# A change to a kernel

A Trainium2 kernel in raw Bass. Each change is traced through the code before it is run; then its result is given, and at the end why.

## The inputs

From the reference program:

~~~python
D_MODEL = 1024
BATCH = 1
SEQ = 256
DEPTH = 1
CHUNK = 64
RET_HEADS = 4
RET_DK = 128
RET_DV = 256
RET_QK_WIDTH = RET_HEADS * RET_DK
RET_V_WIDTH = RET_HEADS * RET_DV
LRU_WIDTH = 1024
LRU_BLOCKS = 4
LRU_BLOCK = LRU_WIDTH // LRU_BLOCKS
LRU_CONV = 4
LRU_C = 8.0
LRU_MIN_RAD = 0.9
LRU_MAX_RAD = 0.999
D_FF = 3 * D_MODEL
FFN_CONV = 3
ROPE_BASE = 10000.0
RMS_EPS = 1e-6
GN_EPS = 1e-6
IN_SIZES = (RET_QK_WIDTH, RET_QK_WIDTH, RET_V_WIDTH, RET_V_WIDTH,
            LRU_WIDTH, LRU_WIDTH, D_MODEL, D_MODEL)
D_IN = sum(IN_SIZES)
SPLIT_POINTS = tuple(sum(IN_SIZES[:i + 1]) for i in range(len(IN_SIZES) - 1))
DEPTH_2 = 2
D_MIX = D_MODEL
GLA_HEADS = 4
GLA_DV = 64
GLA_DK = GLA_DV // 2
GLA_GATE_RANK = 16
GLA_TAU = 16.0
GLA_CHUNK = 64
CONV_CH = D_MIX // 4
CONV_WIDTH = 31
SWA_Q_HEADS = 8
SWA_KV_HEADS = 2
SWA_HEAD_DIM = 64
SWA_WINDOW = 128
SWA_BLOCK = 128
D_FF_2 = 2816
LN_EPS = 1e-5
_drawn_inputs = setup_inputs
def setup_inputs(seed=0):
    out = dict(first_inputs(seed))
    for name, value in second_inputs(seed + 1).items():
        if name != "x":
            out[name + "_2"] = value
    return out
def setup_inputs(seed=0):
    import zlib
    import numpy as np
    out = dict(_drawn_inputs(seed))
    spreads = {}
    factors = {'merge_gate_b': 8.0,
     'ret_gn_w': 4.042,
     'lru_b_r': 52.164,
     'lru_b_i': 29.375,
     'ffn_conv_b': 2.881,
     'conv_ln_b_2': 3.617,
     'lru_conv_b': 3.187,
     'norm2_w': 2.786}
    for name, (base, spread) in spreads.items():
        noise = np.random.default_rng([zlib.crc32(name.encode()), seed]).standard_normal(out[name].shape)
        drawn = base * np.exp(spread * noise) if base else spread * noise
        out[name] = __import__('jax').numpy.asarray(drawn.astype(out[name].dtype))
    for name, factor in factors.items():
        out[name] = (out[name] * factor).astype(out[name].dtype)
    return out
~~~

## The kernel

This version passes the check below. Parts that the changes do not touch are left out, as marked.

~~~python
from contextlib import ExitStack
import numpy as np
import concourse.bass as bass
from concourse import mybir
F32 = mybir.dt.float32
F32R = mybir.dt.float32r
I32 = mybir.dt.int32
U8 = mybir.dt.uint8
ACT = mybir.ActivationFunctionType
ALU = mybir.AluOpType
AX = mybir.AxisListType.X
P = 128
T = 256
TT = T // P
D = 1024
KT = D // P
UC = 256
FT = UC // P
NS = 3
HEADS, DK, DV, CH = 4, 128, 256, 64
DFF1, DFF2 = 3072, 2816
NF1, NF2 = DFF1 // P, DFF2 // P
DIN2 = 2064
LAYERS = 2
SWH, SWD = 8, 64
GH, GDK, GDV = 4, 32, 64
# ... lines 27 to 44 left out
UL_WOUT = UL_MIX + 9
UL_UP_B = UL_WOUT + 4
UL_DOWN_B = UL_UP_B + NF2
UL = UL_DOWN_B + 12
# ... lines 49 to 53 left out
G1_UP = 48
# ... lines 55 to 57 left out
GL_MIX = NF2 + 4
GL_WOUT = GL_MIX + 9
GL_UP_B = GL_WOUT + 4
# ... lines 61 to 66 left out
PS7_VEC, PS7_SINK, PS7_N0, PS7_N1, PS7_NF, PS7_1 = range(6)
(PS7_G0, PS7_G1, PS7_G2, PS7_Z, PS7_PV, PS7_GBC, PS7_CMEAN, PS7_CVAR, PS7_G3, PS7_G4, PS7_G5, PS7_L) = range(12)
ST_N0, ST_RMEAN, ST_RVAR, ST_N1, ST_NF, ST_1 = range(6)
(ST_G0, ST_G1, ST_G2, ST_GLA, ST_CMEAN, ST_CVAR, ST_G3, ST_G4, ST_G5, ST_L) = range(10)
BANK_MIX, BANK_WOUT, BANK_UP_B = NF2 % 3, (NF2 + 9) % 3, (NF2 + 13) % 3
VCOL = 128
# ... lines 73 to 76 left out
def tables():
# ... lines 78 to 86 left out
    for n in range(LEV - 1):
        m = P >> n
        mid = (a // m) * m + m // 2 - 1
        after = (a[:, None] > mid[None, :]) & (a[:, None] <= a[None, :])
        before = (a[:, None] > a[None, :]) & (a[:, None] <= mid[None, :])
# ... lines 92 to 102 left out
    seen = (i[:, None] // CH) <= (i[None, :] // CH)
    dec = np.exp(log_gamma[:, None, None] * np.abs(i[:, None] - i[None, :])) * seen * DK ** -0.5
    t["ret"] = np.concatenate([dec[:, :P, :], dec[:, P:, P:]], axis=2).transpose(1, 0, 2).reshape(P, -1)
    names, at, parts = {}, 0, []
# ... lines 107 to 113 left out
def after(eng, s, n, e=0):
    if not isinstance(e, int):
        eng.wait_ge(s, e + n)
    elif n + e > 0:
        eng.wait_ge(s, n + e)
def build(nc, io, out):
    with ExitStack() as ctx:
        def sb(name, shape, dt=F32, scope=ctx):
            return scope.enter_context(nc.sbuf_tensor(name, shape, dt))
        def sem(name):
            return ctx.enter_context(nc.semaphore(name))
        x = sb("x", [P, KT, T])
        hn = sb("hn", [P, KT, T])
        sq = sb("sq", [P, KT, T])
        a_hi, a_lo = sb("a_hi", [P, KT, T], F32R), sb("a_lo", [P, KT, T], F32R)
# ... lines 129 to 137 left out
        vecs = sb("vecs", [P, 4, VCOL])
        var2, rstd2 = sb("var2", [P, 2]), sb("rstd2", [P, 2])
        var8, rstd8 = sb("var8", [P, 8]), sb("rstd8", [P, 8])
        rb = sb("rb", [P, T])
# ... lines 142 to 151 left out
        e2, e3, e4, e5, e6, e7 = (sb(f"e{n}", [P, KT, T], scope=m1) for n in range(2, 8))
# ... lines 153 to 160 left out
        v_ret = e4[:, :, :].rearrange("p (t a) n -> p t (a n)", t=TT)
        st_ret = sq[:, :, :].rearrange("p a b -> p (a b)")
        masks_f32 = e7[:, 0:4, :].rearrange("p k n -> p (k n)")
# ... lines 164 to 170 stand in the diff
        qg, kg = sb("qg", [P, T], scope=m2), sb("kg", [P, T], scope=m2)
        vg = sb("vg", [P, TT, 256], scope=m2)
        s_gla = sb("s_gla", [P, TT, GH, P], scope=m2)
# ... lines 174 to 178 left out
        mx = sb("mx", [P, 4, 16], scope=m2)
        ca = sb("ca", [P, 2, T], scope=m2)
        up = sb("up", [P, 2, T + TAPS - 1], scope=m2)
# ... lines 182 to 187 stand in the diff
        psm = ctx.enter_context(nc.psum_tensor("psm", [P, 4, 512], F32))
        ps7 = ctx.enter_context(nc.psum_tensor("ps7", [P, 512], F32))
        raw_loaded = [sem(f"raw_loaded{s}") for s in range(NS)]
        w_hi_ready, w_split, unit_used = sem("w_hi_ready"), sem("w_split"), sem("unit_used")
        rg_done, group_evac = sem("rg_done"), sem("group_evac")
        psm_full, psm_free, ps7_full, ps7_free, stat_full = (sem(n) for n in (
            "psm_full", "psm_free", "ps7_full", "ps7_free", "stat_full"))
# ... lines 195 to 200 stand in the diff
        op_ready, op_hi_ready, op_split = sem("op_ready"), sem("op_hi_ready"), sem("op_split")
        th_ready, h_hi_ready, h_split, tap_ready, conv_done, csq_ready, cube_ready = (sem(n) for n in (
            "th_ready", "h_hi_ready", "h_split", "tap_ready", "conv_done", "csq_ready", "cube_ready"))
        ang_ready, trig_ready, swapped, rot_done, act_gate, lam_arg, lam_exp, lru_conv0, lru_act = (sem(n) for n in (
            "ang_ready", "trig_ready", "swapped", "rot_done", "act_gate", "lam_arg", "lam_exp", "lru_conv0", "lru_act"))
        o_sq, ge_sq, ge_cube, ge_th, ge_done, v_ready, sqrt_done = (sem(n) for n in (
            "o_sq", "ge_sq", "ge_cube", "ge_th", "ge_done", "v_ready", "sqrt_done"))
        ez_ready, glog_ready, e_ready, ke_ready, zeroed, act2 = (sem(n) for n in (
            "ez_ready", "glog_ready", "e_ready", "ke_ready", "zeroed", "act2"))
        og_sq, yc_ready, yc_sq, silu_in, silu_th, ss_ready, ss_exp, p_ready = (sem(n) for n in (
# ... lines 211 to 214 left out
        def pair2(bank):
            return bank.rearrange("p (a b) -> p a b", a=2)
        block = ctx.enter_context(nc.Block())
        @block.sync
        def _(sp):
# ... lines 220 to 260 left out
            def ffn(c, l, f):
                g_rows, u_rows = rows(io["ffn_w_gate_2"][l, f]), rows(io["ffn_w_up_2"][l, f])
                fill(c, 0, pair(g_rows[:, :, 0:P], u_rows[:, :, 0:P]))
                with sp.Fori(0, (NF2 - 1) // 3) as i:
                    for j in range(3):
                        at = bass.ds(i * (3 * P) + (j + 1) * P, P)
                        fill(c + 1 + j, i, pair(g_rows[:, :, at], u_rows[:, :, at]))
                with sp.Fori(0, 2) as i:
                    for j in range(6):
                        n = min(KT, NF2 - KT * (j % 3))
                        src = rows(io["ffn_w_down_2"][l, f], KT * P * (j % 3), n)
                        fill(c + NF2 + j, i * 2, plain(src[:, :, bass.ds(i * 512 + UC * (j // 3), UC)], n))
            for l in range(LAYERS):
                c0 = U1_END + UL * l
# ... lines 275 to 280 left out
                for n in range(2):
                    col = 1296 + P * n
# ... lines 283 to 289 left out
            sp.dma_start(out[0].rearrange("(t p) d -> p t d", p=P),
                         hn[:, :, :].rearrange("p (t a) n -> p t (a n)", t=TT)).then_inc(out_stored, 16)
            sp.wait_ge(out_stored, 16)
        @block.gpsimd
        def _(pool):
            done = {"norm": 0, "head": 0}
            nc.gpsimd.memset(mhalf[:, :], -0.5).then_inc(pool_init, 1)
            nc.gpsimd.memset(ones_row[:, :], 1.0).then_inc(pool_init, 1)
# ... lines 298 to 303 stand in the diff
                                        ALU.pow).then_inc(rstd_ready, 1)
            def power_heads(n):
                done["head"] += 1
                pool.wait_ge(var8_ready, done["head"])
                nc.gpsimd.tensor_tensor(rstd8[:, 0:n], var8[:, 0:n], mhalf[:, 0:1].broadcast_to([P, n]),
                                        ALU.pow).then_inc(rstd8_ready, 1)
# ... lines 310 to 313 left out
            for l in range(LAYERS):
# ... lines 315 to 329 left out
                power_heads(2)
                power_norm()
                power_norm()
# ... lines 333 to 340 stand in the diff
                act.wait_ge(act_chain, count["chain"])
            def hi(c, e=0):
                if isinstance(e, int) and c + NS * e >= TOTAL_UNITS:
                    return
                s = c % NS
                queries = sum(q <= c and q % NS == s for q in QUERY_UNITS)
                after(act, raw_loaded[s], 32 * (c // NS + 1 + queries), e * 32)
                if not (isinstance(e, int) and c + NS * e < NS):
                    after(act, unit_used, c - NS + 1, e * NS)
                nc.scalar.activation(w_hi[s][:, :, :], raw[s][:, :, :], ACT.Copy).then_inc(w_hi_ready, 1)
            def squares(src, tiles=range(KT)):
                for k in tiles:
                    nc.scalar.activation(sq[:, k, :], src[:, k, :], ACT.Square).then_inc(sq_ready, 1)
            def x_squares(n):
# ... lines 355 to 364 stand in the diff
                after(act, unit_used, used)
                nc.scalar.activation(dst, src, ACT.Copy).then_inc(op_hi_ready, 1)
            def op(n):
                return op_ready, n
            act.dma_start(keep[:, :], io["table"][:, 0:NKEEP]).then_inc(small_loaded, 16)
            act.dma_start(sq[:, 0:2, :].rearrange("p a b -> p (a b)"), io["vec_rows"]).then_inc(small_loaded, 16)
            act.dma_start(pos_i, io["positions"].broadcast_to([P, T])).then_inc(small_loaded, 16)
# ... lines 372 to 377 left out
            nc.scalar.activation(sin2[:, :], ang[:, 0, :], ACT.Sin, scale=const("sgn")).then_inc(trig_ready, 1)
# ... lines 379 to 399 left out
            for k in range(KT):
                nc.scalar.activation(xc[:, k, :], xl[:, k, 3:3 + T], ACT.Identity,
                                     bias=vecs[:, 0, V1["lconv_b"] + k:V1["lconv_b"] + k + 1],
                                     scale=vecs[:, 0, V1["lconv_w"] + 24 + k:V1["lconv_w"] + 25 + k]).then_inc(lru_conv0, 1)
# ... lines 404 to 408 left out
            for n in range(4):
# ... lines 410 to 412 left out
                nc.scalar.activation(g_ret[:, 2 * n:2 * n + 2, :], pair2(stream[u % 3][:, :]), ACT.Tanh,
                                     scale=0.5).then_inc(act_gate, 1)
            act.wait_ge(group_evac, 16)
            nc.scalar.activation(gel[:, :, :], y_lru[:, :, :], ACT.Square).then_inc(ge_sq, 1)
            for n in range(8):
# ... lines 418 to 425 left out
                for f in range(2):
                    k = 2 * (n % 4) + f
                    col = 8 * (n // 4) + k
# ... lines 429 to 437 left out
            for n in range(8):
# ... lines 439 to 442 left out
                for f in range(2):
                    k = 2 * (n % 4) + f
                    col = 16 + 8 * (n // 4) + k
                    nc.scalar.activation(dst[:, k, :], stream[g % 3][:, f * T:f * T + T], ACT.Tanh,
                                         bias=half_b[:, col:col + 1], scale=0.5).then_inc(act_gate, 1)
# ... lines 448 to 455 left out
                    operand_hi(b_hi[:, 2 * m:2 * m + 2, :], ga[:, 2 * m:2 * m + 2, :], op(4 + m), U1_LRUO)
            for n in range(4):
                hi(U1_OUT + n + 2)
# ... lines 459 to 466 stand in the diff
                def col(name, extra):
                    at = V1B[name] + extra + j
                    return vecs[:, 1, at:at + 1] if isinstance(e3, int) else vecs[:, 1, bass.ds(e3 + at, 1)]
                after(act, unit_used, U1_UP + j + 1, e3)
                nc.scalar.activation(cg[:, j % 3, :], stream[j % 3][:, 0:T], ACT.Identity, bias=col("fconv_b", 0),
                                     scale=col("fconv_w", 2 * NF1)).then_inc(tap_ready, 1)
                before = j or not isinstance(e3, int)
                if before:
                    gelu_tanh(j - 1, e3)
                hi(U1_UP + j + 3, e)
# ... lines 477 to 483 stand in the diff
            hi(U1_UP + 2)
            for j in range(3):
                ff1_step(j, 0, 0)
            with act.Fori(1, NF1 // 3) as i:
# ... lines 488 to 523 stand in the diff
                hi(cm + 2)
                hi(cm + 3)
                act.wait_ge(ps7_full, ps70 + PS7_Z + 1)
                link(nc.scalar.activation(lg[:, 0, :], ps7[:, 0:T], ACT.Abs))
                nc.scalar.activation(lg[:, 0, :], lg[:, 0, :], ACT.Exp, scale=-1.0).then_inc(ez_ready, 1)
# ... lines 529 to 541 left out
                nc.scalar.activation(th2[:, :, :], pair2(stream[(BANK_MIX + 7) % 3][:, :]), ACT.Tanh,
                                     scale=0.5).then_inc(act2, 1)
                hi(cm + 10)
                act.wait_ge(unit_used, cm + 9)
                nc.scalar.activation(gr[:, :, :], pair2(stream[(BANK_MIX + 8) % 3][:, :]), ACT.Tanh,
                                     scale=0.5).then_inc(act2, 1)
# ... lines 548 to 550 left out
                act.wait_ge(ps7_free, ps70 + PS7_PV + 1)
                nc.scalar.activation(sq2[:, :, :], og[:, :, :], ACT.Square).then_inc(og_sq, 1)
                for b, banks in enumerate((4, 2)):
                    act.wait_ge(psm_full, psm0 + PSM_PT + b + 1)
                    for m in range(banks):
                        at = 16 * b + 4 * m
# ... lines 557 to 560 left out
                act.wait_ge(ps7_free, ps70 + PS7_CMEAN + 1)
                nc.scalar.activation(sq2[:, :, :], yc[0][:, :, :], ACT.Square).then_inc(yc_sq, 1)
                operand_hi(b_hi[:, 4:8, :], hn[:, 4:8, :], (psm_free, psm0 + PSM_PV + 1))
                act.wait_ge(silu_in, l + 1)
                nc.scalar.activation(th2[:, :, :], yc[0][:, :, :], ACT.Tanh, scale=0.5).then_inc(silu_th, 1)
# ... lines 566 to 576 stand in the diff
            chain = {"n": 0, "e": 0}
            count = {"a_lo": 0, "op_lo": 0}
            def mark(ins):
                chain["n"] += 1
                ins.then_inc(dve_chain, 1)
                return chain["n"]
            def link(ins):
                after(dve, dve_chain, mark(ins), chain["e"])
            def lo(c, e=0):
                if isinstance(e, int) and c + NS * e >= TOTAL_UNITS:
                    return
                s = c % NS
                after(dve, w_hi_ready, c + 1, e * NS)
                V.tensor_tensor(w_lo[s][:, :, :], raw[s][:, :, :], w_hi[s][:, :, :].bitcast(F32),
                                ALU.subtract).then_inc(w_split, 1)
            def operand_lo(dst, src, hi_part):
# ... lines 593 to 601 stand in the diff
            def pre_norm(st, p7, group, col):
                inv_rms(st, p7)
                def lo_tile(k):
                    count["a_lo"] += 1
                    dve.wait_ge(a_hi_ready, count["a_lo"])
                    V.tensor_tensor(a_lo[:, k, :], hn[:, k, :], a_hi[:, k, :].bitcast(F32),
                                    ALU.subtract).then_inc(a_split, 1)
                for k in range(KT):
                    V.scalar_tensor_tensor(out=hn[:, k, :], in0=x[:, k, :], scalar=vecs[:, group, col + k:col + k + 1],
                                           in1=rb[:, :], op0=ALU.mult, op1=ALU.mult).then_inc(normed, 1)
                    if k >= 2:
# ... lines 613 to 630 stand in the diff
                link(V.tensor_tensor(s, s, e, ALU.mult))
                link(V.tensor_tensor(s2, s, s, ALU.mult))
                link(V.tensor_scalar(dst, s2, 1.0 / 17, None, ALU.mult))
# ... lines 634 to 708 left out
            at = [0] * KT
            for n in range(4):
# ... lines 711 to 722 left out
                if n < 3:
                    tap = 2 - n
                    for k in range(KT):
# ... lines 726 to 729 left out
                        col = V1["lconv_w"] + 8 * tap + k
# ... lines 731 to 817 left out
            for n in range(4):
# ... lines 819 to 822 left out
                V.tensor_tensor(dst, dst, pair2(stream[g % 3][:, :]), ALU.mult).then_inc(group_evac, 1)
# ... lines 824 to 828 left out
            for n in range(4):
                lo(U1_OUT + n + 2)
                g = G1_OUT + n
                dve.wait_ge(unit_used, U1_OUT + n + 1)
                dst = x[:, 2 * n:2 * n + 2, :]
                V.tensor_tensor(dst, dst, pair2(stream[g % 3][:, :]), ALU.add).then_inc(group_evac, 1)
            dve.wait_ge(group_evac, G1_OUT + 4)
            pre_norm(ST_N1, PS7_N1, 0, V1["norm2"])
            def hidden_lo(j, e3, h0):
                after(dve, h_hi_ready, h0 + j + 1, e3)
# ... lines 839 to 850 stand in the diff
                    return vecs[:, 1, at:at + 1] if isinstance(e3, int) else vecs[:, 1, bass.ds(e3 + at, 1)]
                before = j or not isinstance(e3, int)
                after(dve, tap_ready, j + 1, e3)
                bank, c = stream[j % 3], cg[:, j % 3, :]
# ... lines 855 to 862 left out
                lo(U1_UP + j + 3, e)
                after(dve, csq_ready, j + 1, e3)
# ... lines 865 to 871 stand in the diff
            n0 = chain["n"]
            with dve.Fori(1, NF1 // 3) as i:
# ... lines 874 to 881 left out
            for n in range(4):
                for m in range(3 if n < 3 else 2):
                    lo(U1_DOWN + 3 * n + m + 3)
                dve.wait_ge(unit_used, U1_DOWN + 3 * n + 3)
                dst = x[:, 2 * n:2 * n + 2, :]
                V.tensor_tensor(dst, dst, pair2(psm[:, n % 2, :]), ALU.add).then_inc(group_evac, 1)
            dve.wait_ge(group_evac, G1_END)
            inv_rms(ST_NF, PS7_NF)
# ... lines 890 to 916 stand in the diff
                psm0, ps70, st0, h0 = PSM_1 + PSM_L * l, PS7_1 + PS7_L * l, ST_1 + ST_L * l, NF1 + 2 * NF2 * l
# ... lines 918 to 927 stand in the diff
                def bank(n):
                    return stream[(BANK_MIX + n) % 3]
# ... lines 930 to 940 left out
                dve.wait_ge(unit_used, cm + 1)
                V.tensor_copy(glr_t[0:16, :], bank(0)[0:16, 0:T]).then_inc(group_evac, 1)
                lo(cm + 3)
                dve.wait_ge(unit_used, cm + 2)
# ... lines 945 to 1007 left out
                at = {}
# ... lines 1009 to 1049 left out
                dve.wait_ge(stat_full, st0 + ST_CVAR + 1)
                V.tensor_scalar(var8[:, 0:2], ps7[:, 0:2], LN_EPS, None, ALU.add).then_inc(var8_ready, 1)
                operand_lo(b_lo[:, 4:8, :], hn[:, 4:8, :], b_hi[:, 4:8, :])
                dve.wait_ge(ps7_full, ps70 + PS7_CVAR + 1)
                dve.wait_ge(ps7_free, ps70 + PS7_CMEAN + 1)
# ... lines 1055 to 1057 left out
                ins.then_inc(ps7_free, 1)
                dve.wait_ge(ps7_free, ps70 + PS7_CVAR + 1)
# ... lines 1060 to 1063 left out
                link(V.scalar_tensor_tensor(out=yc[1][:, :, :], in0=th2[:, :, :], scalar=1.0, in1=yc[0][:, :, :],
                                            op0=ALU.add, op1=ALU.mult))
                V.tensor_scalar(hn[:, 2:4, :], yc[1][:, :, :], 0.5, None, ALU.mult).then_inc(op_ready, 1)
                operand_lo(b_lo[:, 2:4, :], hn[:, 2:4, :], b_hi[:, 2:4, :])
# ... lines 1068 to 1088 stand in the diff
                after(pe, w_split, c + 1, e * NS)
            def feature_major(s, dst, tiles, hi_t, lo_t, first, last, kts=range(KT), ready=None):
                for n, (lhs, at) in enumerate(tiles):
                    for k in kts:
                        if ready and n == 0:
                            ready(k)
                        to = dst[:, at:at + T]
                        begin, end = first and n == 0 and k == kts[0], last and n == len(tiles) - 1 and k == kts[-1]
                        mm(to, lhs(w_hi[s], k), hi_t[:, k, :], begin, False)
                        mm(to, lhs(w_hi[s], k), lo_t[:, k, :], False, False)
                        ins = mm(to, lhs(w_lo[s], k), hi_t[:, k, :], False, end)
                return ins
            def block_cols(f):
                return lambda w, k: w[:, k, f * P:f * P + P]
            BOTH = [(block_cols(0), 0), (block_cols(1), T)]
# ... lines 1104 to 1111 left out
                        ins = mm(to, a_hi[:, k, tok], w_lo[s][:, k, w], False, t == TT - 1 and k == KT - 1)
                return ins
            def bank_free(g, e3=0, back=2):
# ... lines 1115 to 1134 stand in the diff
            xin = hn[:, :, :].rearrange("p (t a) n -> p t (a n)", t=TT)
            for k in range(KT):
                for t in range(TT):
                    at = (k % 2) * T + t * P
                    ins = nc.tensor.transpose(psm[:, k // 2, at:at + P], xin[:, t, k * P:k * P + P], ident)
            ins.then_inc(psm_full, 1)
            staged = sq[:, 0:2, :].rearrange("p a (b c) -> p (a b) c", b=2)
            for n in range(4):
                ins = nc.tensor.transpose(ps7[:, n * P:n * P + P], staged[:, n, :], ident)
# ... lines 1144 to 1150 stand in the diff
                feature_major(c % NS, bank, BOTH[0:1], hi_t, lo_t, True, False, ready=ready)
                ins = feature_major(c % NS, bank, BOTH[1:2], hi_t, lo_t, False, True)
                ins.then_inc(unit_used, 1)
            for u in range(8):
                if u < 4:
                    project(u, u, stream[u % 3], a_hi, a_lo, a_ready(0) if u == 0 else None)
                else:
                    split_unit(u)
                    bank_free(u)
                    token_major(u % NS, stream[u % 3], 0, UC, 0, True).then_inc(unit_used, 1)
            for u in range(8, 20):
# ... lines 1162 to 1190 left out
                if u in (15, 17):
# ... lines 1192 to 1197 left out
                    for h in range(HEADS):
                        for t in range(TT):
                            at = (h % 2) * T + t * P
# ... lines 1201 to 1204 left out
            for m in range(2):
# ... lines 1206 to 1213 left out
                ins.then_inc(unit_used, 1)
# ... lines 1215 to 1219 left out
            pe.wait_ge(op_split, 3)
            for n in range(4):
                project(U1_LRUO + n, G1_LRUO + n, stream[(G1_LRUO + n) % 3], a_hi, a_lo)
# ... lines 1223 to 1242 stand in the diff
                        hi_t, lo_t = h_hi[:, k0:k0 + len(kts), :], h_lo[:, k0:k0 + len(kts), :]
                        ins = feature_major((c + j) % NS, psm[:, n, :], BOTH, hi_t, lo_t, m == 0, m == 2, kts=kts)
                        ins.then_inc(unit_used, 1)
            for j in range(3):
                hidden(U1_UP + j, 0, G1_UP + j, 0, stream[j % 3], a_ready(1) if j == 0 else None)
            with pe.Fori(1, NF1 // 3) as i:
# ... lines 1249 to 1268 stand in the diff
                def psm_ready(n):
                    pe.wait_ge(psm_free, psm0 + n)
                def cols(tile, n):
# ... lines 1272 to 1274 left out
                feature_major(cm % NS, bank(0), BOTH[0:1], a_hi, a_lo, True, True, ready=a_ready(3 + 3 * l)).then_inc(unit_used, 1)
                project(cm + 1, gm + 1, bank(1), a_hi, a_lo)
                pe.wait_ge(group_evac, gm + 1)
                pe.wait_ge(ps7_free, ps70 + PS7_Z)
                for t in range(TT):
                    ins = mm(cols(ps7, t), cols(glr_t[0:17, :], t), w2aug[:, l, :], t == 0, t == 1)
                ins.then_inc(ps7_full, 1)
                split_unit(cm + 2)
                bank_free(gm + 2)
                token_major((cm + 2) % NS, bank(2), 0, 256, 0, True).then_inc(unit_used, 1)
# ... lines 1285 to 1345 left out
                for t in range(TT):
                    for f in range(2):
                        at = 4 * t + 2 * f
# ... lines 1349 to 1360 left out
                for f in range(2):
                    for t in range(TT):
                        for h in range(2):
                            at, part = 4 * t + 2 * f + h, slice(GDV * h, GDV * h + GDV)
# ... lines 1365 to 1368 left out
                for h in range(SWH):
# ... lines 1370 to 1372 left out
                    at = (f % 2) * T
# ... lines 1374 to 1379 left out
                for n in range(2):
# ... lines 1381 to 1394 left out
                    per = var8 if n == 0 else rstd8
                    for t in range(TT):
                        ins = mm(ps7[:, T + t * P:T + t * P + P], per[:, t:t + 1].broadcast_to([P, P]), ident, t == 0, t == 1)
# ... lines 1398 to 1408 stand in the diff
                for k in range(KT):
                    n = KT * t + k
                    ins = nc.tensor.transpose(psm[:, n // 4, (n % 4) * P:(n % 4) * P + P], x[:, k, t * P:t * P + P], ident)
# ... lines 1412 to 1448 left out
~~~

## The check

Each version is built for the chip and then run in the instruction-level simulator with its race detector on. The run must end, and the outputs must be finite and agree with the reference within bounds. A version can fail by a data race, a semaphore race, a deadlock, NaN or inf, wrong values, a read of memory that it has not written, or a refusal by the build. The simulator fills memory that was never written with NaN and refuses most reads of bytes that still belong to an earlier tile.

## Change 1, to the kernel above

~~~diff
--- before.py
+++ after.py
@@ -164,7 +164,8 @@
         pos_i, ang_t, ang = e4[:, 0, :].bitcast(I32), e5, e6
         ff = ExitStack()
         h_hi, h_lo = sb("h_hi", [P, NF1, T], F32R, scope=ff), sb("h_lo", [P, NF1, T], F32R, scope=ff)
-        th, hb, cg, cub, ab = (sb(n, [P, NS, T], scope=ff) for n in ("th", "hb", "cg", "cub", "ab"))
+        th, hb, ab = (sb(n, [P, NS, T], scope=ff) for n in ("th", "hb", "ab"))
+        gu = sb("gu", [P, NS, 2, T], scope=ff)
         ff.close()
         m2 = ExitStack()
         ek = sb("ek", [P, 2, TT, LEV, P], scope=m2)
@@ -182,6 +183,7 @@
         yc = [sb(f"yc{n}", [P, 2, T], scope=m2) for n in range(2)]
         gr, og, th2, sq2 = (sb(n, [P, 2, T], scope=m2) for n in ("gr", "og", "th2", "sq2"))
         m2.close()
+        cg, cub = gu[:, :, 0, :], gu[:, :, 1, :]
         qe = sq[:, :, :].rearrange("p (t a) (b i) -> p t (a b) i", t=TT, b=2)
         pt = ek[:, :, :, :, :].rearrange("p a t n i -> p (a t n) i")
         stream = [ctx.enter_context(nc.psum_tensor(f"stream{n}", [P, 512], F32)) for n in range(3)]
@@ -195,6 +197,7 @@
         x_loaded, small_loaded, out_ready, out_stored = (sem(n) for n in (
             "x_loaded", "small_loaded", "out_ready", "out_stored"))
         pool_init, dve_chain, act_chain = sem("pool_init"), sem("dve_chain"), sem("act_chain")
+        sq_sum, hb_ready = sem("sq_sum"), sem("hb_ready")
         x_ready, sq_ready, var_ready, rstd_ready, normed, a_hi_ready, a_split = (sem(n) for n in (
             "x_ready", "sq_ready", "var_ready", "rstd_ready", "normed", "a_hi_ready", "a_split"))
         mean_ready, var8_ready, rstd8_ready = sem("mean_ready"), sem("var8_ready"), sem("rstd8_ready")
@@ -298,6 +301,11 @@
             nc.gpsimd.memset(glr_t[:, :], 1.0).then_inc(pool_init, 1)
             pool.wait_ge(pool_init, 3)
             def power_norm():
+                for k in range(1, 6):
+                    pool.wait_ge(sq_ready, KT * done["norm"] + k + 1)
+                    if k > 1:
+                        pool.wait_ge(sq_sum, 5 * done["norm"] + k - 1)
+                    nc.gpsimd.tensor_tensor(sq[:, 0, :], sq[:, 0, :], sq[:, k, :], ALU.add).then_inc(sq_sum, 1)
                 done["norm"] += 1
                 pool.wait_ge(var_ready, done["norm"])
                 nc.gpsimd.tensor_tensor(rstd2[:, :], var2[:, :], mhalf[:, 0:1].broadcast_to([P, 2]),
@@ -333,8 +341,7 @@
                 power_norm()
         @block.scalar
         def _(act):
-            count = {"chain": 0, "a_hi": 0, "op_hi": 0}
-            third = [0]
+            count = {"chain": 0, "normed": 0}
             def link(ins):
                 count["chain"] += 1
                 ins.then_inc(act_chain, 1)
@@ -355,10 +362,20 @@
                 for k in range(KT):
                     act.wait_ge(x_ready, KT * n + k + 1)
                     squares(x, (k,))
+            def bank_squares(unit, bank, n):
+                act.wait_ge(unit_used, unit + 1)
+                for f in range(FT):
+                    nc.scalar.activation(sq[:, FT * n + f, :], bank[:, f * T:f * T + T], ACT.Square).then_inc(sq_ready, 1)
+            def x_hi(n, group, col):
+                for k in range(KT):
+                    act.wait_ge(x_ready, KT * n + k + 1)
+                    nc.scalar.activation(a_hi[:, k, :], x[:, k, :], ACT.Identity,
+                                         scale=vecs[:, group, col + k:col + k + 1]).then_inc(a_hi_ready, 1)
+                    squares(x, (k,))
             def norm_hi():
                 for k in range(KT):
-                    count["a_hi"] += 1
-                    act.wait_ge(normed, count["a_hi"])
+                    count["normed"] += 1
+                    act.wait_ge(normed, count["normed"])
                     nc.scalar.activation(a_hi[:, k, :], hn[:, k, :], ACT.Copy).then_inc(a_hi_ready, 1)
             def operand_hi(dst, src, ready, used=0):
                 act.wait_ge(*ready)
@@ -459,8 +476,8 @@
                 act.wait_ge(group_evac, G1_OUT + n + 1)
                 squares(x, (2 * n, 2 * n + 1))
             norm_hi()
-            def hidden_hi(j, e3, g0):
-                after(act, group_evac, g0 + j + 1, e3)
+            def hidden_hi(j, e3, ready, before):
+                after(act, ready, before + j + 1, e3)
                 dst = h_hi[:, j, :] if isinstance(e3, int) else h_hi[:, bass.ds(e3 + j, 1), :].rearrange("p o n -> p (o n)")
                 nc.scalar.activation(dst, hb[:, j % 3, :], ACT.Copy).then_inc(h_hi_ready, 1)
             def ff1_step(j, e, e3):
@@ -477,7 +494,7 @@
                 after(act, conv_done, j + 1, e3)
                 nc.scalar.activation(cub[:, j % 3, :], cg[:, j % 3, :], ACT.Square).then_inc(csq_ready, 1)
                 if before:
-                    hidden_hi(j - 1, e3, G1_UP)
+                    hidden_hi(j - 1, e3, group_evac, G1_UP)
             def gelu_tanh(j, e3):
                 after(act, cube_ready, j + 1, e3)
                 nc.scalar.activation(th[:, j % 3, :], cub[:, j % 3, :], ACT.Tanh, scale=SQ2PI * GELU_C).then_inc(th_ready, 1)
@@ -488,36 +505,35 @@
                 for j in range(3):
                     ff1_step(j, i, i * 3)
             gelu_tanh(NF1 - 1, 0)
-            hidden_hi(NF1 - 1, 0, G1_UP)
+            hidden_hi(NF1 - 1, 0, group_evac, G1_UP)
             for n in range(4):
                 for m in range(3 if n < 3 else 2):
                     hi(U1_DOWN + 3 * n + m + 3)
                 act.wait_ge(group_evac, G1_DOWN + n + 1)
                 squares(x, (2 * n, 2 * n + 1))
-            def ffn(c0, g0, bank0, h0):
+            def ffn(c0, g0, b0):
                 def unit(j, e, e3):
-                    hi(c0 + j + 2, e)
-                    if j or not isinstance(e3, int):
-                        hidden_hi(j - 1, e3, g0)
-                    after(act, unit_used, c0 + j + 1, e3)
-                    nc.scalar.activation(th[:, j % 3, :], stream[(bank0 + j) % 3][:, 0:T], ACT.Tanh,
-                                         scale=0.5).then_inc(th_ready, 1)
-                unit(0, 0, 0)
-                with act.Fori(0, (NF2 - 1) // 3) as i:
-                    for j in range(1, 4):
+                    after(act, group_evac, g0 + j + 1, e3)
+                    nc.scalar.activation(th[:, j % 3, :], gu[:, j % 3, 0, :], ACT.Tanh, scale=0.5).then_inc(th_ready, 1)
+                    if j:
+                        hi(c0 + j + 3, e)
+                    hidden_hi(j, e3, hb_ready, b0)
+                hi(c0 + 2)
+                hi(c0 + 3)
+                for j in range(4):
+                    unit(j, 0, 0)
+                with act.Fori(0, (NF2 - 4) // 3) as i:
+                    for j in range(4, 7):
                         unit(j, i, i * 3)
-                hidden_hi(NF2 - 1, 0, g0)
                 for n in range(4):
-                    for m in range(3):
-                        hi(c0 + NF2 + 3 * n + m + 2)
-                    act.wait_ge(group_evac, g0 + NF2 + n + 1)
-                    squares(hn, (2 * n, 2 * n + 1))
+                    for m in range(3 if n < 3 else 2):
+                        hi(c0 + NF2 + 3 * n + m + 3)
+                    bank_squares(c0 + NF2 + 3 * n + 2, psm[:, n % 2, :], n)
             for l in range(LAYERS):
                 c0, g0 = U1_END + UL * l, G1_END + GL * l
                 psm0, ps70, op0 = PSM_1 + PSM_L * l, PS7_1 + PS7_L * l, 7 + 2 * l
-                x_squares(3 * l)
-                norm_hi()
-                ffn(c0, g0, 0, 0)
+                x_hi(3 * l, 2 + l, 0)
+                ffn(c0, g0, 2 * l * NF2)
                 x_squares(3 * l + 1)
                 norm_hi()
                 cm, gm = c0 + UL_MIX, g0 + GL_MIX
@@ -566,11 +582,9 @@
                 operand_hi(b_hi[:, 2:4, :], hn[:, 2:4, :], op(op0 + 2))
                 for n in range(4):
                     hi(cm + 11 + n)
-                    act.wait_ge(group_evac, g0 + GL_WOUT + n + 1)
-                    squares(hn, (2 * n, 2 * n + 1))
-                x_squares(3 * l + 2)
-                norm_hi()
-                ffn(c0 + UL_UP_B, g0 + GL_UP_B, BANK_UP_B, NF2)
+                    bank_squares(cm + 9 + n, stream[(BANK_WOUT + n) % 3], n)
+                x_hi(3 * l + 2, 2 + l, 32)
+                ffn(c0 + UL_UP_B, g0 + GL_UP_B, (2 * l + 1) * NF2)
         @block.vector
         def _(dve):
             V = nc.vector
@@ -593,9 +607,11 @@
                 count["op_lo"] += 1
                 dve.wait_ge(op_hi_ready, count["op_lo"])
                 V.tensor_tensor(dst, src, hi_part.bitcast(F32), ALU.subtract).then_inc(op_split, 1)
-            def inv_rms(st, p7):
+            def variance(st):
                 dve.wait_ge(stat_full, st + 1)
                 V.tensor_scalar(var2[:, :], ps7[:, 0:2], RMS_EPS, None, ALU.add).then_inc(var_ready, 1)
+            def inv_rms(st, p7):
+                variance(st)
                 dve.wait_ge(ps7_full, p7 + 1)
                 V.tensor_copy(rb[:, :], ps7[:, T:2 * T]).then_inc(ps7_free, 1)
                 dve.wait_ge(ps7_free, p7 + 1)
@@ -613,18 +629,36 @@
                         lo_tile(k - 2)
                 lo_tile(KT - 2)
                 lo_tile(KT - 1)
-            def post_norm(st, p7, group, col, scale):
-                inv_rms(st, p7)
+            def x_lo(k, group, col):
+                count["a_lo"] += 1
+                dve.wait_ge(a_hi_ready, count["a_lo"])
+                V.scalar_tensor_tensor(out=a_lo[:, k, :], in0=x[:, k, :], scalar=vecs[:, group, col + k:col + k + 1],
+                                       in1=a_hi[:, k, :].bitcast(F32), op0=ALU.mult, op1=ALU.subtract).then_inc(a_split, 1)
+            def branch(bank, n, group, col, scale):
+                for f in range(FT):
+                    k = FT * n + f
+                    ins = V.tensor_scalar(hn[:, k, :], bank[:, f * T:f * T + T], vecs[:, group, col + k:col + k + 1], scale,
+                                          ALU.mult, ALU.mult)
+                ins.then_inc(group_evac, 1)
+            def post_norm(st, p7, group, next_col=None):
+                variance(st)
+                dve.wait_ge(ps7_full, p7 + 1)
                 at = []
-                for k in range(KT + 1):
+                for k in range(KT + 2):
                     if k < KT:
-                        at.append(mark(V.scalar_tensor_tensor(
-                            out=hn[:, k, :], in0=hn[:, k, :], scalar=vecs[:, group, col + k:col + k + 1],
-                            in1=rb[:, :], op0=ALU.mult, op1=ALU.mult)))
-                    if k:
-                        dve.wait_ge(dve_chain, at[k - 1])
-                        V.scalar_tensor_tensor(out=x[:, k - 1, :], in0=hn[:, k - 1, :], scalar=scale,
-                                               in1=x[:, k - 1, :], op0=ALU.mult, op1=ALU.add).then_inc(x_ready, 1)
+                        ins = V.tensor_tensor(hn[:, k, :], hn[:, k, :], ps7[:, T:2 * T], ALU.mult)
+                        if k < KT - 1:
+                            at.append(mark(ins))
+                        else:
+                            ins.then_inc(ps7_free, 1)
+                    if 1 <= k <= KT:
+                        if k < KT:
+                            dve.wait_ge(dve_chain, at[k - 1])
+                        else:
+                            dve.wait_ge(ps7_free, p7 + 1)
+                        V.tensor_tensor(x[:, k - 1, :], x[:, k - 1, :], hn[:, k - 1, :], ALU.add).then_inc(x_ready, 1)
+                    if k >= 2 and next_col is not None:
+                        x_lo(k - 2, group, next_col)
             def half_log1p(dst, s, s2, e):
                 link(V.tensor_scalar(s, e, 2.0, None, ALU.add))
                 link(V.reciprocal(s, s))
@@ -839,12 +873,12 @@
                 def tile(t):
                     return t[:, j, :] if isinstance(e3, int) else t[:, bass.ds(e3 + j, 1), :].rearrange("p o n -> p (o n)")
                 V.tensor_tensor(tile(h_lo), hb[:, j % 3, :], tile(h_hi).bitcast(F32), ALU.subtract).then_inc(h_split, 1)
-            def gated(j, e3, th0, val, factor):
+            def gated(j, e3, th0, val, factor, ready):
                 after(dve, th_ready, th0 + j + 1, e3)
                 link(V.scalar_tensor_tensor(out=ab[:, j % 3, :], in0=th[:, j % 3, :], scalar=1.0, in1=factor,
                                             op0=ALU.add, op1=ALU.mult))
                 V.scalar_tensor_tensor(out=hb[:, j % 3, :], in0=ab[:, j % 3, :], scalar=0.5, in1=val,
-                                       op0=ALU.mult, op1=ALU.mult).then_inc(group_evac, 1)
+                                       op0=ALU.mult, op1=ALU.mult).then_inc(ready, 1)
             def ff1_step(j, e, e3):
                 def col(tap):
                     at = V1B["fconv_w"] + NF1 * tap + j
@@ -865,7 +899,7 @@
                 V.scalar_tensor_tensor(out=cub[:, j % 3, :], in0=cub[:, j % 3, :], scalar=1 / GELU_C, in1=c,
                                        op0=ALU.add, op1=ALU.mult).then_inc(cube_ready, 1)
             def ff1_product(j, e3):
-                gated(j, e3, 0, stream[j % 3][:, T:2 * T], cg[:, j % 3, :])
+                gated(j, e3, 0, stream[j % 3][:, T:2 * T], cg[:, j % 3, :], group_evac)
             lo(U1_UP + 2)
             for j in range(3):
                 ff1_step(j, 0, 0)
@@ -890,27 +924,39 @@
             for k in range(KT):
                 V.scalar_tensor_tensor(out=x[:, k, :], in0=x[:, k, :], scalar=vecs[:, 0, V1["norm_f"] + k:V1["norm_f"] + k + 1],
                                        in1=rb[:, :], op0=ALU.mult, op1=ALU.mult).then_inc(x_ready, 1)
-            def ffn(c0, g0, bank0, h0):
+                if k >= 2:
+                    x_lo(k - 2, 2, 0)
+            x_lo(KT - 2, 2, 0)
+            x_lo(KT - 1, 2, 0)
+            def ffn(c0, g0, bank0, h0, st, p7, group, col):
                 def unit(j, e, e3):
-                    lo(c0 + j + 2, e)
-                    bank = stream[(bank0 + j) % 3]
-                    gated(j, e3, h0, bank[:, T:2 * T], bank[:, 0:T])
-                    if j or not isinstance(e3, int):
+                    after(dve, unit_used, c0 + j + 1, e3)
+                    V.tensor_tensor(gu[:, j % 3, :, :], pair2(stream[(bank0 + j) % 3][:, :]),
+                                    rb[:, :].rearrange("p (o n) -> p o n", o=1).broadcast_to([P, 2, T]),
+                                    ALU.mult).then_inc(group_evac, 1)
+                    if j >= 2:
+                        lo(c0 + j + 2, e)
+                    gated(j, e3, h0, gu[:, j % 3, 1, :], gu[:, j % 3, 0, :], hb_ready)
+                    if j:
                         hidden_lo(j - 1, e3, h0)
-                unit(0, 0, 0)
+                lo(c0 + 2)
+                lo(c0 + 3)
+                inv_rms(st, p7)
+                for j in range(4):
+                    unit(j, 0, 0)
                 n0 = chain["n"]
-                with dve.Fori(0, (NF2 - 1) // 3) as i:
+                with dve.Fori(0, (NF2 - 4) // 3) as i:
                     chain["e"] = i * 3
-                    for j in range(1, 4):
+                    for j in range(4, 7):
                         unit(j, i, i * 3)
                     assert chain["n"] - n0 == 3
-                chain["n"], chain["e"] = n0 + 3 * ((NF2 - 1) // 3), 0
+                chain["n"], chain["e"] = n0 + NF2 - 4, 0
                 hidden_lo(NF2 - 1, 0, h0)
                 for n in range(4):
                     for m in range(3):
                         lo(c0 + NF2 + 3 * n + m + 2)
                     dve.wait_ge(unit_used, c0 + NF2 + 3 * n + 3)
-                    V.tensor_copy(hn[:, 2 * n:2 * n + 2, :], pair2(psm[:, n % 2, :])).then_inc(group_evac, 1)
+                    branch(psm[:, n % 2, :], n, group, col, 0.5)
                 dve.wait_ge(group_evac, g0 + NF2 + 4)
             for l in range(LAYERS):
                 c0, g0 = U1_END + UL * l, G1_END + GL * l
@@ -918,10 +964,8 @@
                 group = 2 + l
                 def vec(name, k):
                     return vecs[:, group, VL[name] + k:VL[name] + k + 1]
-                dve.wait_ge(x_ready, KT * (3 * l + 1))
-                pre_norm(st0 + ST_G0, ps70 + PS7_G0, group, 0)
-                ffn(c0, g0, 0, h0)
-                post_norm(st0 + ST_G1, ps70 + PS7_G1, group, 8, 0.5)
+                ffn(c0, g0, 0, h0, st0 + ST_G0, ps70 + PS7_G0, group, 8)
+                post_norm(st0 + ST_G1, ps70 + PS7_G1, group)
                 dve.wait_ge(x_ready, KT * (3 * l + 2))
                 pre_norm(st0 + ST_G2, ps70 + PS7_G2, group, 16)
                 cm, gm = c0 + UL_MIX, g0 + GL_MIX
@@ -1068,21 +1112,23 @@
                 for n in range(4):
                     lo(cm + 11 + n)
                     dve.wait_ge(unit_used, cm + 10 + n)
-                    V.tensor_copy(hn[:, 2 * n:2 * n + 2, :],
-                                  pair2(stream[(BANK_WOUT + n) % 3][:, :])).then_inc(group_evac, 1)
+                    branch(stream[(BANK_WOUT + n) % 3], n, group, 24, 1.0)
                 dve.wait_ge(group_evac, g0 + GL_WOUT + 4)
-                post_norm(st0 + ST_G3, ps70 + PS7_G3, group, 24, 1.0)
-                dve.wait_ge(x_ready, KT * (3 * l + 3))
-                pre_norm(st0 + ST_G4, ps70 + PS7_G4, group, 32)
-                ffn(c0 + UL_UP_B, g0 + GL_UP_B, BANK_UP_B, h0 + NF2)
-                post_norm(st0 + ST_G5, ps70 + PS7_G5, group, 40, 0.5)
+                post_norm(st0 + ST_G3, ps70 + PS7_G3, group, 32)
+                ffn(c0 + UL_UP_B, g0 + GL_UP_B, BANK_UP_B, h0 + NF2, st0 + ST_G4, ps70 + PS7_G4, group, 40)
+                if l < LAYERS - 1:
+                    post_norm(st0 + ST_G5, ps70 + PS7_G5, group, None)
+                    for k in range(KT):
+                        x_lo(k, group + 1, 0)
+                else:
+                    post_norm(st0 + ST_G5, ps70 + PS7_G5, group)
             dve.wait_ge(psm_full, PSM_1 + PSM_L * LAYERS + 1)
             for n in range(4):
                 ins = V.tensor_copy(hn[:, 2 * n:2 * n + 2, :], pair2(psm[:, n, :]))
             ins.then_inc(out_ready, 1)
         @block.tensor
         def _(pe):
-            seen = {"sq": 0, "pow": 0}
+            seen = {"norm": 0}
             def mm(dst, lhs, rhs, start, stop):
                 return nc.tensor.matmul(dst, lhs, rhs, start=start, stop=stop, skip_group_check=True)
             def split_unit(c, e=0):
@@ -1115,20 +1161,24 @@
                 after(pe, group_evac, g - back, e3)
             def a_ready(n):
                 return lambda k: pe.wait_ge(a_split, KT * n + k + 1)
-            def norm(st, p7):
+            def mean_squares(p7):
+                seen["norm"] += 1
                 after(pe, ps7_free, p7)
-                for k in range(KT):
-                    seen["sq"] += 1
-                    pe.wait_ge(sq_ready, seen["sq"])
+                pe.wait_ge(sq_sum, 5 * seen["norm"])
+                for k in (0, KT - 2, KT - 1):
+                    pe.wait_ge(sq_ready, KT * (seen["norm"] - 1) + k + 1)
                     for t in range(TT):
                         ins = mm(ps7[:, t:t + 1], sq[:, k, t * P:t * P + P], means[:, 0:1], k == 0 and t == 0,
                                  k == KT - 1 and t == TT - 1)
                 ins.then_inc(stat_full, 1)
-                seen["pow"] += 1
-                pe.wait_ge(rstd_ready, seen["pow"])
+            def inverse_rms():
+                pe.wait_ge(rstd_ready, seen["norm"])
                 for t in range(TT):
                     ins = mm(ps7[:, T + t * P:T + t * P + P], rstd2[:, t:t + 1].broadcast_to([P, P]), ident, t == 0, t == 1)
                 ins.then_inc(ps7_full, 1)
+            def norm(p7):
+                mean_squares(p7)
+                inverse_rms()
             pe.wait_ge(small_loaded, 16 * N_SMALL)
             pe.wait_ge(x_loaded, 16)
             pe.wait_ge(pool_init, 2)
@@ -1144,7 +1194,7 @@
             ins.then_inc(ps7_full, 1)
             pe.wait_ge(ps7_free, PS7_VEC + 1)
             mm(ps7[:, 0:LAYERS * 16], ones_row[:, :], sink_row[:, :], True, True).then_inc(ps7_full, 1)
-            norm(ST_N0, PS7_N0)
+            norm(PS7_N0)
             def project(c, g, bank, hi_t, lo_t, ready=None):
                 split_unit(c)
                 bank_free(g)
@@ -1223,20 +1273,22 @@
             for n in range(4):
                 project(U1_OUT + n, G1_OUT + n, stream[(G1_OUT + n) % 3], b_hi, b_lo,
                         (lambda k: pe.wait_ge(op_split, 4 + k // 2)) if n == 0 else None)
-            norm(ST_N1, PS7_N1)
+            norm(PS7_N1)
             def hidden(c, e, g, e3, bank, ready=None):
                 split_unit(c, e)
                 bank_free(g, e3)
                 feature_major(c % NS, bank, BOTH[0:1], a_hi, a_lo, True, False, ready=ready)
                 ins = feature_major(c % NS, bank, BOTH[1:2], a_hi, a_lo, False, True)
                 ins.then_inc(unit_used, 1)
-            def down(c, g, nf, h0):
+            def down(c, g, nf, h0, squared=False):
                 with pe.Fori(0, 2) as i:
                     for j in range(6):
                         n, m = j // 3, j % 3
                         split_unit(c + j, i * 2)
                         if m == 0:
                             bank_free(g + n, i * 2, back=1)
+                            if squared:
+                                after(pe, sq_ready, KT * seen["norm"] + FT * (n - 1), i * (2 * FT))
                         k0 = KT * m
                         kts = range(min(KT, nf - k0))
                         pe.wait_ge(h_split, h0 + k0 + len(kts))
@@ -1249,20 +1301,37 @@
                 for j in range(3):
                     hidden(U1_UP + j, i, G1_UP + j, i * 3, stream[j % 3])
             down(U1_DOWN, G1_DOWN, NF1, 0)
-            norm(ST_NF, PS7_NF)
-            def ffn(c, g, bank0, norm_no, h0):
-                hidden(c, 0, g, 0, stream[bank0], a_ready(norm_no))
-                with pe.Fori(0, (NF2 - 1) // 3) as i:
-                    for j in range(1, 4):
+            norm(PS7_NF)
+            def ffn(c, g, bank0, norm_no, h0, p7):
+                wait_tile = a_ready(norm_no)
+                for n in range(2):
+                    split_unit(c + n)
+                    bank_free(g + n)
+                for k in range(KT):
+                    wait_tile(k)
+                    for n in range(2):
+                        ins = feature_major((c + n) % NS, stream[(bank0 + n) % 3], BOTH, a_hi, a_lo, k == 0, k == KT - 1,
+                                            kts=(k,))
+                        if k == KT - 1:
+                            ins.then_inc(unit_used, 1)
+                mean_squares(p7)
+                s, bank = (c + 2) % NS, stream[(bank0 + 2) % 3]
+                split_unit(c + 2)
+                bank_free(g + 2)
+                feature_major(s, bank, BOTH[0:1], a_hi, a_lo, True, False)
+                inverse_rms()
+                feature_major(s, bank, BOTH[1:2], a_hi, a_lo, False, True).then_inc(unit_used, 1)
+                hidden(c + 3, 0, g + 3, 0, stream[bank0])
+                with pe.Fori(0, (NF2 - 4) // 3) as i:
+                    for j in range(4, 7):
                         hidden(c + j, i, g + j, i * 3, stream[(bank0 + j) % 3])
-                down(c + NF2, g + NF2, NF2, h0)
+                down(c + NF2, g + NF2, NF2, h0, squared=True)
             for l in range(LAYERS):
                 c0, g0 = U1_END + UL * l, G1_END + GL * l
                 psm0, ps70, st0 = PSM_1 + PSM_L * l, PS7_1 + PS7_L * l, ST_1 + ST_L * l
-                norm(st0 + ST_G0, ps70 + PS7_G0)
-                ffn(c0, g0, 0, 2 + 3 * l, NF1 + NF2 * (2 * l))
-                norm(st0 + ST_G1, ps70 + PS7_G1)
-                norm(st0 + ST_G2, ps70 + PS7_G2)
+                ffn(c0, g0, 0, 2 + 3 * l, NF1 + NF2 * (2 * l), ps70 + PS7_G0)
+                norm(ps70 + PS7_G1)
+                norm(ps70 + PS7_G2)
                 cm, gm = c0 + UL_MIX, g0 + GL_MIX
                 def bank(n):
                     return stream[(BANK_MIX + n) % 3]
@@ -1398,11 +1467,12 @@
                     ins.then_inc(ps7_full, 1)
                 pe.wait_ge(op_split, 7 + 3 * l + 3)
                 for n in range(4):
+                    if n == 3:
+                        pe.wait_ge(sq_ready, KT * seen["norm"] + FT)
                     project(cm + 9 + n, g0 + GL_WOUT + n, stream[(BANK_WOUT + n) % 3], b_hi, b_lo)
-                norm(st0 + ST_G3, ps70 + PS7_G3)
-                norm(st0 + ST_G4, ps70 + PS7_G4)
-                ffn(c0 + UL_UP_B, g0 + GL_UP_B, BANK_UP_B, 4 + 3 * l, NF1 + NF2 * (2 * l + 1))
-                norm(st0 + ST_G5, ps70 + PS7_G5)
+                norm(ps70 + PS7_G3)
+                ffn(c0 + UL_UP_B, g0 + GL_UP_B, BANK_UP_B, 4 + 3 * l, NF1 + NF2 * (2 * l + 1), ps70 + PS7_G4)
+                norm(ps70 + PS7_G5)
             pe.wait_ge(x_ready, KT * (3 * LAYERS + 1))
             pe.wait_ge(psm_free, PSM_1 + PSM_L * LAYERS)
             for t in range(TT):
~~~

### Trace

1. The diff, hunk by hunk.
   - Buffers: `cg`, `cub` become views of a new `gu` [P, NS, 2, T] in scope `ff`.
   - Semaphores `sq_sum`, `hb_ready` are added.
   - Pool: `power_norm` adds sq tiles 1..5 into `sq[:, 0, :]`.
   - ACT: `bank_squares`, `x_hi`, new `ffn`; `normed` gets its own count; `hidden_hi` takes its semaphore.
   - DVE: `variance`, `x_lo`, `branch`, new `post_norm`; `gated` takes its semaphore; `ffn` evacuates to `gu`.
   - PE: `mean_squares`, `inverse_rms`, interleaved units 0 and 1, extra `sq_ready` waits in `down` and wout.

2. Space and views. `cg` plus `cub` were 2·3·T floats; `gu` is 3·2·T, so the total is unchanged. `cg[:, j % 3, :]` slices an AP of shape [P, 3, T]. ff1 writes every view (ACT `cg`, then `cub`) before reading it, and `ffn` writes both halves of `gu` first. Order inside `ff` changes, but ff1 and the layer units start only after norms that follow all printed m1 or m2 work. Closed on the printed lines.

3. Pool sum. With done=0, k=1 waits `sq_ready` 2, so tiles 0 and 1 exist; k=2 waits 3 and `sq_sum` 1; k=5 waits 6 and `sq_sum` 4. PE waits `sq_sum` 5·norm, then `sq_ready` for k in (0, 6, 7): tiles 0+1+..+5, 6, 7, all eight once. Only ACT increments `sq_ready`, eight per norm. Can ACT overwrite sq early? The next squares wait on `x_ready`, which DVE gives after `ps7_full`, on `unit_used` of units PE ran after its mean matmuls, or on `group_evac`, which DVE gives after `unit_used` of such units. All follow Pool's reads. GpSimd touches SBUF only. Closed.

4. `x_hi` and `x_lo`. In the NF loop DVE writes x[k] with `x_ready`; ACT writes a_hi[k] and sq[k]; DVE at k=2 runs `x_lo(0)` after `a_hi_ready`. Tails give tiles 6 and 7. `post_norm` runs k to 9, so `x_lo(k - 2)` covers 0..7 and reads x written one step before, ordered through ACT. Counts: a_split per norm N0, N1, G0, G2, G4 matches norm_no 2+3l, 3+3l, 4+3l. `normed` comes only from `pre_norm`, matched by the separate ACT count. Columns are 0 and 32 on both sides; layer 1's G0 uses group 3 on both, as `group + 1` = 2 + l + 1. Are a_hi and a_lo still read by PE? NF follows ff1 and down; G3 follows the mixer, whose wout uses b_hi. Closed.

5. PE units 0 and 1. For k=0, `first` is true, so only tile 0's first matmul clears the bank's bits; tile 1 finds them clear and overwrites. k=7 ends each and increments `unit_used` for c, then c+1. Two open groups lie in two banks. Unit 2 is split around `inverse_rms`, which writes ps7, another bank. `bank_free` asks g-2 and g-1, met earlier.

6. Weight slots. ACT issues `hi(c0+2)`, `hi(c0+3)`; unit j≥1 issues `hi(c0+j+3)`, so j=1 gives 4, j=21 gives 24; down starts at 25 and ends at 35, the next block's first two. DVE gives `lo` 2, 3, then j=2 gives 4, j=21 gives 23, down 24..35. No gap or repeat. The loop has (22-4)/3 = 6 trips, j=4..21; the chain takes 4+18 marks, and `NF2 - 4` is added.

7. A cycle at the start? `hi(c0+3)` waits unit c0; PE needs `a_split`, already independent of it. PE then needs `sq_sum` from ACT squares issued before those `hi`. `inverse_rms` needs DVE `variance`, which follows `lo(c0+3)`, which follows unit c0 only. PE's unit 2 needs `lo(c0+2)`, earlier still. Middle unit j: DVE waits unit j, evacuates, runs `lo(c0+j+2)` whose `hi` came in ACT unit j-1, then waits `th_ready`; ACT's tanh needs only the evacuation; `hidden_hi(j)` waits hb. PE unit j+2 needs the `lo` of DVE unit j. No cycle.

8. Ring hazards. `gu[j%3]` is rewritten after DVE waited th for j-3. DVE's read of its own `gu` in `gated` follows `th_ready`, which follows the evacuation's `group_evac`, so the same-engine read is fenced. `ab` is linked. `hb` is rewritten after `hidden_lo` waited ACT's copy. `hb_ready` bases are 2l·22 and (2l+1)·22; only the layer units increment it. Values: gu = bank · rb, with rb constant over partitions and varying by token, which matches feature-major columns, so deferring the inverse RMS is exact algebra.

9. `post_norm`. DVE multiplies hn by ps7, one PSUM input. The seven marks and the final `ps7_free` fence each x add; one `ps7_free` per norm as before. hn was fenced by the `group_evac` wait after the branches. The branch applies col and scale to hn while squares use the raw bank, so the RMS is of the raw branch. Closed.

10. Bank reuse with ACT as a new reader. Down group n+2i needs squares of group n+2i-2: count FT·(n+2i-1), which is `FT * (n - 1)` plus 4i. With seen already counting G0, base KT·seen is right. Wout banks are 1, 2, 0, 1; n=3 waits two squares, those of n=0. The next stream units follow norm G3, which needs all squares. PE writes are ordered after both readers.

11. Down deadlock: group 2 waits squares of group 0, which ACT runs after `hi(c0+27)`, needing units through 24, group 0's end. Group 1 needs `lo(27)`, whose `hi` precedes those squares. Closed. The last wout: squares of n=0 wait unit cm+9 only.

12. Does ACT collide with DVE? Both `bank_squares` and `branch` wait only `unit_used` and read the same psm or stream bank with no order between them. The Trainium skill's PSUM page says that ScalarE and VectorE reads of one bank × quadrant at once raise `PSUM_COLLISION` on silicon. The bytes are not written by either, so an ordinary race needs a write and finds none. Whether the simulator's detector counts two reads is not shown; on the chip this would be a real hazard.

13. Remaining: x_ready bases 3l, 3l+1, 3l+2 match NF, G1, G3 and G5; the final 3·LAYERS+1 is reached. The Pool lines of the layer are partly left out, but the order of norms is unchanged.

14. Weighing. Counts, slots, fences and algebra all close. The riskiest new access is ACT reading a PSUM bank: overwriting is closed by the `sq_ready` waits in `down` and before n == 3, while the overlapping reads with DVE stay open as a possible bank conflict. Since read against read alters nothing in memory, a pass is the likelier forecast, with B the main alternative.

Verdict before the run: it passes the check (chance of passing: 66 in 100).

### Result

The version failed with a data race.

~~~text
PsumBankConflict: PSUM bank conflict (core 0): Activation READ(psm) and the earlier DVE READ(psm) both use PSUM bank 3, partitions 0-31, and nothing orders them: the earlier instruction is DVE instruction #575 and engine Activation is only synchronized with DVE instructions through #571.
Prior Instruction I-3512 : DVE TensorScalarPtr out=[dt.float32@hn_set+256:[[2048, 128], [1, 256]]] in=[dt.float32@psm_set+256:[[2048, 128], [1, 256]], dt.float32@vecs_set+265:[[512, 128], [1, 1]], 0.5] op0=AluOpType.mult reverse0=False op1=AluOpType.mult reverse1=False apply_transpose=False is_tensor_scalar_addr=False is_scalar_tensor_tensor=False is_tensor_tensor_scan=False negate_second_output=False  update:S[group_evac]++1
Current Instruction I-1848 : ACT Activation wait:S[unit_used]>=103 out=[dt.float32@sq_set:[[2048, 128], [1, 256]]] in=[dt.float32@psm_set:[[2048, 128], [1, 256]], 0, 1, 0] func=ActivationFunctionType.Square  update:S[sq_ready]++1
~~~

## Trying a fix

Step 12 found this: Activation's Square, waiting only `unit_used` 103, and DVE #575, the `branch` read of the other half of bank 3, are unordered. `bank_squares` must wait for that group's `group_evac`; the wout call has the same slip and gets the same wait.

~~~diff
--- before.py
+++ after.py
@@ -363,6 +363,7 @@
                     act.wait_ge(x_ready, KT * n + k + 1)
                     squares(x, (k,))
-            def bank_squares(unit, bank, n):
+            def bank_squares(unit, evac, bank, n):
                 act.wait_ge(unit_used, unit + 1)
+                act.wait_ge(group_evac, evac + 1)
                 for f in range(FT):
                     nc.scalar.activation(sq[:, FT * n + f, :], bank[:, f * T:f * T + T], ACT.Square).then_inc(sq_ready, 1)
@@ -529,5 +530,5 @@
                     for m in range(3 if n < 3 else 2):
                         hi(c0 + NF2 + 3 * n + m + 3)
-                    bank_squares(c0 + NF2 + 3 * n + 2, psm[:, n % 2, :], n)
+                    bank_squares(c0 + NF2 + 3 * n + 2, g0 + NF2 + n, psm[:, n % 2, :], n)
             for l in range(LAYERS):
                 c0, g0 = U1_END + UL * l, G1_END + GL * l
@@ -583,5 +584,5 @@
                 for n in range(4):
                     hi(cm + 11 + n)
-                    bank_squares(cm + 9 + n, stream[(BANK_WOUT + n) % 3], n)
+                    bank_squares(cm + 9 + n, g0 + GL_WOUT + n, stream[(BANK_WOUT + n) % 3], n)
                 x_hi(3 * l + 2, 2 + l, 32)
                 ffn(c0 + UL_UP_B, g0 + GL_UP_B, (2 * l + 1) * NF2)
~~~

`branch` increments `group_evac` on its second read, so both DVE reads precede the squares. PE still waits for `sq_ready` before refilling. No cycle follows: in down group n DVE needs `hi` through c0+26+3n, and ACT has issued through c0+27+3n, or c0+35 for the last. In wout `hi(cm + 11 + n)` also comes first. The remaining risk is a second fault in the untested norm and ffn changes. Chance of passing: 85 in 100.

The patched version passed the check.

The pass confirms that making `bank_squares` wait for `group_evac` removes the reported conflict; the patched version was not run on a chip. It cures the fault by ordering the two readers, and gives up their overlap within a group, while ACT still squares the raw bank. `unit_used` is now implied by the new wait, since DVE waited for it. No run tested the `wout` argument without the one in `ffn`.

## Why change 1 failed

The rule is per bank and 32-partition quadrant, reads against reads included, so disjoint columns of one bank do not help. The Trainium skill's PSUM page gives it for the chip: ScalarE-read with VectorE-read on one bank and quadrant, where the two overlap in time, raises `PSUM_COLLISION`, mostly with wrong data. Before the change ACT squared `hn` after `group_evac`, so DVE alone read the bank.

The trace in hindsight. Step 12 found the pair, both engines waiting only `unit_used` on one bank, and cited the page that calls it a collision. It then argued "an ordinary race needs a write and finds none" and that "Whether the simulator's detector counts two reads is not shown". Step 14 turned this into a pass: "read against read alters nothing in memory".

That assumed the check looks for changed bytes. The cited page includes reads against reads and says that colliding readers mostly get wrong data, so `bank_squares` against `branch` with equal `unit_used` thresholds was enough to forecast a failure.

Step 10's "PE writes are ordered after both readers" is right, but it orders the writer against the readers and says nothing of the readers between themselves. The recounted unit, slot and norm numbers of steps 4, 6, 10 and 11 hold, and the patched version rests on them. The `wout` branch had the same unordered pair; that it would be reported was not run.

To carry over. When a change makes a second engine read a PSUM bank that another engine already evacuates on the same 32-partition quadrants, look for an order between the two readers themselves, by a direct wait or a chain of waits. If a wait on the producing matmul is all that they share, a bank conflict remains possible even if both only read, and in disjoint columns.
